# A change to a kernel

A Trainium2 kernel in raw Bass. Each change is traced through the code before it is run; then its result is given, and at the end why.

## The inputs

From the reference program:

~~~python
D_MODEL = 1024
BATCH = 1
SEQ = 128
DEPTH = 1
DEC_BATCH = 1
DEC_SEQ = 1024
PAST_LEN = 128
GRID_W = 64
D_MIX = D_MODEL
D_POOL = D_MIX // 2
POOL_WINDOWS = (2, 4, 8, 16)
POOL_GROUP = D_POOL // len(POOL_WINDOWS)
D_SSM = D_MIX - D_POOL
SSM_P = 16
SSM_G = D_SSM // SSM_P
SSM_N = 64
D_FF = 4 * D_MODEL
EPS = 1e-6
kernel_name = "hybrid_pool_s5_dit_prefix_step"
F32 = jnp.float32
_drawn_inputs = setup_inputs
def setup_inputs(seed: int = 0) -> dict:
    key = jax.random.key(seed)
    ks = iter(jax.random.split(key, 40))
    def nrm(shape, scale):
        return jax.random.normal(next(ks), shape, F32) * scale
    n_idx = jnp.arange(SSM_N, dtype=F32)
    return {
        "x_prompt": nrm((BATCH, SEQ, D_MODEL), 1.0),
        "x_sample": nrm((DEC_BATCH, DEC_SEQ, D_MODEL), 1.0),
        "state_ssm": nrm((DEC_BATCH, DEPTH, 2, SSM_G, SSM_N, 2), 0.3),
        "c": nrm((DEC_BATCH, D_MODEL), 1.0),
        "c_ctx": nrm((D_MODEL,), 1.0),
        "norm_mix": 1.0 + nrm((DEPTH, D_MODEL), 0.02),
        "norm_mlp": 1.0 + nrm((DEPTH, D_MODEL), 0.02),
        "w_ada": nrm((DEPTH, D_MODEL, 6 * D_MODEL), 0.5 * D_MODEL ** -0.5),
        "b_ada": nrm((DEPTH, 6 * D_MODEL), 0.02),
        "w_in": nrm((DEPTH, D_MODEL, D_MIX), D_MODEL ** -0.5),
        "w_out": nrm((DEPTH, D_MIX, D_MODEL), D_MIX ** -0.5),
        "pool_w": nrm((DEPTH, len(POOL_WINDOWS), POOL_GROUP, POOL_GROUP), POOL_GROUP ** -0.5),
        "pool_scale": 1.0 + nrm((DEPTH, D_POOL), 0.1),
        "ssm_a_re": -0.5 + nrm((DEPTH, 2, SSM_G, SSM_N), 0.01),
        "ssm_a_im": math.pi * n_idx + nrm((DEPTH, 2, SSM_G, SSM_N), 0.01),
        "ssm_log_dt": jax.random.uniform(next(ks), (DEPTH, 2, SSM_G), F32,
                                         math.log(1e-3), math.log(1e-1)),
        "ssm_b_re": nrm((DEPTH, 2, SSM_G, SSM_N, SSM_P), (0.5 / SSM_P) ** 0.5),
        "ssm_b_im": nrm((DEPTH, 2, SSM_G, SSM_N, SSM_P), (0.5 / SSM_P) ** 0.5),
        "ssm_c_re": nrm((DEPTH, 2, SSM_G, SSM_P, SSM_N), (0.5 / SSM_N) ** 0.5),
        "ssm_c_im": nrm((DEPTH, 2, SSM_G, SSM_P, SSM_N), (0.5 / SSM_N) ** 0.5),
        "ssm_d": nrm((DEPTH, SSM_G, SSM_P), 1.0),
        "ssm_w_glu": nrm((DEPTH, D_SSM, D_SSM), D_SSM ** -0.5),
        "w_mlp1": nrm((DEPTH, D_MODEL, D_FF), D_MODEL ** -0.5),
        "w_mlp2": nrm((DEPTH, D_FF, D_MODEL), D_FF ** -0.5),
        "norm_out": 1.0 + nrm((D_MODEL,), 0.02),
    }
def setup_inputs(seed=0):
    import zlib
    import numpy as np
    out = dict(_drawn_inputs(seed))
    spreads = {}
    factors = {'state_ssm': 4.738,
     'norm_mix': 3.119,
     'norm_mlp': 6.582,
     'pool_scale': 2.874,
     'ssm_a_re': 4.353,
     'ssm_c_re': 5.579,
     'ssm_c_im': 5.411,
     'norm_out': 2.856}
    for name, (base, spread) in spreads.items():
        noise = np.random.default_rng([zlib.crc32(name.encode()), seed]).standard_normal(out[name].shape)
        drawn = base * np.exp(spread * noise) if base else spread * noise
        out[name] = __import__('jax').numpy.asarray(drawn.astype(out[name].dtype))
    for name, factor in factors.items():
        out[name] = (out[name] * factor).astype(out[name].dtype)
    return out
~~~

## The kernel

This version passes the check below. Parts that the changes do not touch are left out, as marked.

~~~python
import concourse.bass as bass
from concourse import mybir
F32 = mybir.dt.float32
F32R = mybir.dt.float32r
ALU = mybir.AluOpType
ACT = mybir.ActivationFunctionType
P = 128
D = 1024
KB = D // P
LAT, CTX = 1024, 128
T = LAT + CTX
TT = T // P
TG = 384
NG = T // TG
L = 8
CL, CC = LAT // L, CTX // L
CH = CL + CC
G, N, SP = 32, 64, 16
Q = 2 * G
DFF = 4 * D
FC = 256
NFC = DFF // FC
ROWS, GW = 16, 64
EPS = 1e-6
MAGIC = 1.5 * 2.0 ** 23
TWO_PI = (6.28125, 1.93500518798828125e-3, 3.0199159819e-7)
PITCH = GW + 8
PADDED = 31 * PITCH + 8
CPAD = CTX + 16
KBYTE = 1024
RESERVED = 16 * KBYTE + 128
def build(nc, x_prompt, x_sample, state_ssm, c, c_ctx, norm_mix, norm_mlp, w_ada, b_ada, w_in, w_out, pool_w,
          pool_scale, ssm_a_re, ssm_a_im, ssm_log_dt, ssm_b_re, ssm_b_im, ssm_c_re, ssm_c_im, ssm_d,
          ssm_w_glu, w_mlp1, w_mlp2, norm_out, inv_count, y_prompt, y_sample, new_state):
    V, S, PE, GP = nc.vector, nc.scalar, nc.tensor, nc.gpsimd
    def at(name, shape, offset, dt=F32):
        return nc.alloc_sbuf_tensor_at(name, list(shape), dt, offset=offset)
    R_X, R_W, R_RAW, R_A, R_U, R_P, R_S, R_C = (RESERVED + k * 512 for k in (0, 144, 208, 240, 304, 340, 376, 395))
    XH = at("x_hi", [P, KB, T], R_X, F32R)
    XL = at("x_lo", [P, KB, T], R_X + 36 * KBYTE, F32R)
    WH = [at(f"w_hi{i}", [P, 1024], R_W + i * 8 * KBYTE, F32R) for i in range(4)]
    WL = [at(f"w_lo{i}", [P, 1024], R_W + i * 8 * KBYTE + 4 * KBYTE, F32R) for i in range(4)]
    RAW = [at(f"raw{i}", [P, 1024], R_RAW + i * 4 * KBYTE) for i in range(4)]
    XS = [at(f"x_tile{i}", [P, D], R_W + (16 + 4 * i) * KBYTE if i < 2 else R_A + 4 * (i - 1) * KBYTE) for i in range(TT)]
    B2 = at("b_bar_turned", [P, Q, SP], R_W + 24 * KBYTE)
    WB = at("to_state", [P, Q, P], R_A)
    SQ0 = at("square_dump0", [P, D], R_A)
    HT0 = [at(f"h_tile{i}", [P, KB, P], R_S + i * 4 * KBYTE) for i in range(2)]
    PROJ = [at(f"proj{i}", [P, T], R_U + 9 * KBYTE + i * 4608) for i in range(2)]
    POOL = at("pool_in", [P, 4, T], R_P)
    U = at("u_chunks", [P, G, CH], R_U)
    BX = at("b_re_im", [P, Q, SP], R_P)
    BY = at("b_im_re", [P, Q, SP], R_P + 4 * KBYTE)
# ... lines 54 to 56 left out
    def tiny(name, shape):
        n = 4
        for x in shape[1:]:
            n *= x
        small[0] += (n + 31) // 32 * 32
        return at(name, shape, small[0] - (n + 31) // 32 * 32)
    VEC = tiny("vector_rows", [36, P])
    LDT = tiny("log_dt", [Q, 1])
    DT = tiny("dt", [Q, 1])
    AR, AI, EX, TH, KT, RT = (tiny(n, [Q, N]) for n in ("a_re", "a_im", "growth", "angle", "turns", "rest"))
    SR, SH, C0, NR, DEN, RD = (tiny(n, [Q, N]) for n in ("sine", "half_sine", "cosine", "nom", "den", "rden"))
    M1, M2, M3, M4 = (tiny(f"m{i}", [Q, N]) for i in range(4))
    TAB = tiny("tables", [Q, 4, P])
    ZR, ZS, ZT, ZU = (tiny(n, [P, Q]) for n in ("z_re", "z_im_signed", "z_re_signed", "z_im_neg"))
    ZI = tiny("z_im", [P, Q])
    SGN = tiny("sign", [P, 1])
    TB = tiny("b_tmp", [P, Q, SP])
    TW = [tiny(f"to_state_tmp{i}", [P, G, SP]) for i in range(2)]
    PT = [tiny(f"pow_tmp{i}", [P, 4, Q]) for i in range(2)]
    assert small[0] <= R_P
    B1 = at("b_bar", [P, Q, SP], R_C)
    PR = at("pow_re", [P, L + 1, Q], R_C + 4096)
    PI = at("pow_im", [P, L + 1, Q], R_C + 6400)
    ID = at("identity", [P, P], R_C + 8704)
    AQ = at("a8_im_signed", [P, Q], R_C + 9216)
    FIN = at("ctx_final", [P, Q], R_C + 9472)
    ADA = [at(f"ada_cols{i}", [P, 2, KB], R_C + 9728 + 64 * i) for i in range(4)]
    COL = at("vector_cols", [P, 36], R_C + 9984)
    EPSB = at("eps", [P, 1], R_C + 10144)
    CSG = at("c_sign", [P, 1], R_C + 10176)
    ONE = at("ones", [1, 2], R_C + 10208)
    STAT = [at(f"stat{i}", [P, TT], R_S + 8192 + 64 * i) for i in range(3)]
    H = at("states", [P, 2, G, CH], R_X)
    CA = at("from_state", [P, Q, P], R_X + 36 * KBYTE)
    ROW2 = at("ada_row2", [2, 512], R_X + 68 * KBYTE)
# ... lines 92 to 94 left out
    PAD = [at(f"padded{i}", [P, PADDED + CPAD], o) for i, o in enumerate((R_W + 16 * KBYTE, R_S))]
    TP, TQ = (at(f"pair_{n}", [P, 2, 8, CH // 2], R_W + k * KBYTE) for n, k in (("p", 8), ("q", 13)))
    LOC = at("local", [P, G, P], R_W + 8 * KBYTE)
    o = R_W + 8 * KBYTE + 2 * 9536
    PS_, QS_, RS_ = (at(f"step_{n}", [P, 2, Q], o + 512 * k) for k, n in enumerate("pqr"))
    A2R, A2I = (at(f"a16_{n}", [P, Q], o + 4608 + 256 * k) for k, n in enumerate(("re", "im_signed")))
    DD = at("d_diag", [SP, G, SP], o + 1536)
    ST = at("state_rows", [Q, N, 2], o + 1536 + 2048)
    STR = at("state_rows_split", [Q, 2, N], o + 1536 + 2560)
    KK = at("kernels", [SP, G, 15, SP], R_A)
    CT = at("ca_tmp", [P, G, SP], R_A + 30 * KBYTE)
    EST = [at(f"pooled{i}", [P, TG], R_S + i * 1536) for i in range(2)]
    CS = at("c_rows", [P, 8, 3, N], R_X + 36 * KBYTE)
    PWS = at("pool_w_sb", [P, 4, P], R_S + 3072)
    INV = at("inv_count_b", [P, T], R_W + 16 * KBYTE + 9536)
    Y = at("y_chunks", [P, G, CH], R_P)
    ACC = at("acc", [P, TT, D], R_A)
    o3 = R_A + 36 * KBYTE
    YR = at("y_rows", [P, 4, T], o3)
    YH = at("y_hi", [P, 4, TG], o3 + 18 * KBYTE, F32R)
    YL = at("y_lo", [P, 4, TG], o3 + 24 * KBYTE, F32R)
    MP = at("pooled_rows", [P, 4, TG], o3 + 30 * KBYTE)
    SZ = [at(f"sigmoid{i}", [P, TG], o3 + 36 * KBYTE + 1536 * i) for i in range(2)]
    SO = at("ssm_out", [P, TG], o3 + 39 * KBYTE)
    GB = at("gate_b", [P, 2, D], R_C)
    FH = at("f_hi", [P, 2, T], o3, F32R)
    FL = at("f_lo", [P, 2, T], o3 + 9 * KBYTE, F32R)
    RL = [at(f"relu{i}", [P, TG], o3 + 18 * KBYTE + 1536 * i) for i in range(2)]
    FT = [at(f"f_tmp{i}", [P, TG], o3 + 21 * KBYTE + 1536 * i) for i in range(2)]
    BT = [at(f"gated{i}", [P, 512], o3 + 24 * KBYTE + 2048 * i) for i in range(4)]
    HT1 = [at(f"h1_tile{i}", [P, KB, P], o3 + 24 * KBYTE + i * 4 * KBYTE) for i in range(2)]
    XN = [at(f"xn_tile{i}", [P, D], o3 + 32 * KBYTE + i * 4 * KBYTE) for i in range(2)]
    NO = at("norm_out_b", [P, D], o3 + 32 * KBYTE)
    SQ = at("square_dump", [P, D], o3 + 36 * KBYTE)
    SQ1 = at("square_dump1", [P, D], o3 + 8 * KBYTE)
    BT3 = [at(f"gated3_{i}", [P, 512], o3 + 2048 * i) for i in range(4)]
    BANK = [nc.alloc_psum_tensor(f"bank{i}", [P, 512], F32) for i in range(8)]
    def scratch(name, shape):
        return nc.dram_tensor(name, shape, F32, kind="Internal").ap()
    UD, YD, MD = scratch("u_rows", (512, T)), scratch("ssm_rows", (512, T)), scratch("pool_rows", (512, T))
    GD = scratch("gates", (2, 2, D))
# ... lines 136 to 146 left out
    sem = {n: nc.alloc_semaphore(n) for n in names}
    s = type("Sems", (), sem)
    x_in = [s.xt0, s.xt1, s.xt2, s.xt3, s.xt4, s.xt5, s.xt6, s.xt7, s.xt8]
    N_ADA0, N_IN, N_ADA2, N_GLU, N_OUT = 16, 8, 32, 2, 8
    FIRST_IN = N_ADA0
    FIRST_ADA2 = FIRST_IN + N_IN
    FIRST_GLU = FIRST_ADA2 + N_ADA2
    FIRST_OUT = FIRST_GLU + N_GLU
    FIRST_MLP = FIRST_OUT + N_OUT
    raw_in = [s.raw0, s.raw1, s.raw2, s.raw3]
    PARTS = [1, 0, 2, 3, 4, 5]
    def raw_landed(eng, n):
        eng.wait_ge(raw_in[n % 4], 16 * (n // 4 + 1))
    def w_slot(w):
        return w % 2 if w < N_IN else (w - N_IN) % 4
    ada_v = w_ada[0].rearrange("(k p) n -> p k n", p=P)
    in_v = w_in[0].rearrange("(k p) n -> p k n", p=P)
    glu_v = ssm_w_glu[0].rearrange("(k p) n -> p k n", p=P)
    w1_v = w_mlp1[0].rearrange("(k p) n -> p k n", p=P)
    xs_v = x_sample[0].rearrange("(c j) d -> c j d", j=L)
    xp_v = x_prompt[0].rearrange("(c j) d -> j c d", j=L)
    ys_v = y_sample[0].rearrange("(c j) d -> c j d", j=L)
    yp_v = y_prompt[0].rearrange("(c j) d -> j c d", j=L)
    A_STRAIGHT = 96
    B_STRAIGHT = 72
    def turn_banks(t, odd):
        return (BANK[4], BANK[5]) if t % 2 == 0 else (BANK[odd], BANK[odd + 1])
    LAG = 3
    def grid(buf, r0, r1, shift=0):
        o = (r0 + 8) * PITCH + 8
        return buf[:, o:o + (r1 - r0) * PITCH].rearrange("p (r c) -> p r c", c=PITCH)[:, :, shift:shift + GW]
    def ctx(buf, lo, hi):
        return buf[:, PADDED + 8 + lo:PADDED + 8 + hi]
    def pool_window(dve, tt, then, copy, gi):
        w = 2 << gi
        dve.wait_ge(s.pad_zero, 2 * gi + 2)
        dve.wait_ge(s.ev_act, 3 * gi + 3)
        a_, b_ = PAD
        lat_in = POOL[:, gi, 0:LAT].rearrange("p (r c) -> p r c", c=GW)
        then(copy(grid(a_, 0, ROWS), lat_in))
        then(copy(ctx(a_, 0, CTX), POOL[:, gi, LAT:T]))
        first, last = 8 * PITCH + 8, (8 + ROWS - 1) * PITCH + 8 + GW
# ... lines 189 to 211 left out
    def lat_j3(ap):
        return ap.rearrange("p (j c) -> p j c", c=CL)
    uds = [s.ud_w0, s.ud_w1, s.ud_w2, s.ud_w3]
    @block.sync
    def _(sp):
        def free(n):
            m = n - 4
            if m < 0:
                return
            if m < FIRST_IN:
                sp.wait_ge(s.ada_used, m + 1)
            elif m < FIRST_ADA2:
                sp.wait_ge(s.w_split, m - FIRST_IN + 1)
            elif m < FIRST_GLU:
                sp.wait_ge(s.ada_used, N_ADA0 + m - FIRST_ADA2 + 1)
            else:
                sp.wait_ge(s.w_split, N_IN + m - FIRST_GLU + 1)
        def load(n, dst, src):
            free(n)
            sp.dma_start(dst, src).then_inc(raw_in[n % 4], 16)
        def load_ada(n, i):
            part, k = PARTS[i // KB], i % KB
            load(n, RAW[n % 4][:], ada_v[:, k, part * D:(part + 1) * D])
# ... lines 235 to 263 left out
        for i in range(2):
            n = FIRST_OUT + i
            load(n, RAW[n % 4][:], w_out[0, i * P:(i + 1) * P, :])
        sp.wait_ge(s.ev_act, 84)
        yd = YD.rearrange("(g p) t -> p g t", p=SP)
        for j in range(L):
            src = Y[j * SP:(j + 1) * SP, :, :]
            sp.dma_start(yd[:, :, j * CL:(j + 1) * CL], src[:, :, 0:CL]).then_inc(s.yd_w, 16)
            sp.dma_start(yd[:, :, LAT + j * CC:LAT + (j + 1) * CC], src[:, :, CL:CH]).then_inc(s.yd_w, 16)
        sp.wait_ge(s.yd_w, 16 * 16)
        yds = YD.rearrange("(k p) t -> p k t", p=P)
        for g, q in enumerate((s.yr0, s.yr1, s.yr2)):
            sp.dma_start(YR[:, :, g * TG:(g + 1) * TG], yds[:, :, g * TG:(g + 1) * TG]).then_inc(q, 16)
        sp.wait_ge(s.fin_ready, 1)
        sp.dma_start(new_state[0, 0].rearrange("d g n r -> (d g) (n r)"), ST[:].rearrange("q n r -> q (n r)")).then_inc(s.fin_out, 16)
        sp.wait_ge(s.md_w0, 16 * 6)
        sp.wait_ge(s.md_w1, 16 * 6)
        mds = MD.rearrange("(k p) t -> p k t", p=P)
        for g in range(NG):
            if g:
                sp.wait_ge(s.mix_pool, g)
            sp.dma_start(MP[:], mds[:, :, g * TG:(g + 1) * TG]).then_inc(s.mp_in, 16)
            if g == 0:
                sp.dma_start(ACC[:, 0:L, :], xs_v).then_inc(s.acc_in, 16)
                for j in range(L):
                    sp.dma_start(ACC[j * CC:(j + 1) * CC, L, :], xp_v[j]).then_inc(s.acc_in, 16)
        for i in range(2, N_OUT):
            n = FIRST_OUT + i
            load(n, RAW[n % 4][:], w_out[0, i * P:(i + 1) * P, :])
        with sp.Fori(0, NFC) as ch:
            for i in range(4):
                n = FIRST_MLP + i
                sp.wait_ge(s.w_split, ch * 4 + (N_IN + n - 4 - FIRST_GLU + 1))
                if i < 2:
                    dst, src = RAW[n % 4][:].rearrange("p (k f) -> p k f", k=4), w1_v[:, 4 * i:4 * i + 4, bass.ds(ch * FC, FC)]
# ... lines 299 to 311 left out
    def _(gp):
        GP.memset(ID[:], 0.0).then_inc(s.id_zero, 1)
        gp.wait_ge(s.id_zero, 1)
        GP.affine_select(out=ID[:], in_=ID[:], compare_op=ALU.not_equal, fill=1.0, base=0, pattern=[[-1, P]],
                         channel_multiplier=1).then_inc(s.id_ready, 1)
# ... lines 317 to 328 left out
        def window_setup(gi):
            if gi:
                gp.wait_ge(s.pooled, gi)
            for i in range(2):
                GP.memset(PAD[i][:], 0.0).then_inc(s.pad_zero, 1)
                gp.wait_ge(s.pad_zero, 2 * gi + i + 1)
            gp.dma_start(INV[:], inv_count[gi].partition_broadcast(P)).then_inc(s.inv_in, 16)
# ... lines 336 to 343 left out
        for d in range(2):
            for j in range(L):
# ... lines 346 to 356 left out
                gp.wait_ge(s.ca, 2 * n)
                GP.tensor_tensor(out, out, CT[:], ALU.add).then_inc(s.ca_ready, 1)
        gp.wait_ge(s.ca_ready, 2 * L)
        gp.wait_ge(s.dd_in, 16)
        GP.tensor_tensor(DD[:], DD[:], ID[0:SP, 0:SP].unsqueeze(1).to_broadcast([SP, G, SP]), ALU.mult).then_inc(s.dd_ready, 1)
        gp.wait_ge(s.kk_ready, 16)
        gp.wait_ge(s.filled, 4)
        kv = KK[:].rearrange("p g e c -> p g (e c)")
        for j in range(L):
            gp.dma_start(LOC[j * SP:(j + 1) * SP, :, :], kv[:, :, (L - 1 - j) * SP:(L - 1 - j) * SP + P]).then_inc(s.loc_in, 16)
        gp.wait_ge(s.gates_w, 16 * 2 * 2)
        gp.wait_ge(s.cx_h, 1)
        gp.dma_start(GB[:].rearrange("p a d -> p (a d)"), GD[0].rearrange("a d -> (a d)").partition_broadcast(P)).then_inc(s.gb_in, 16)
        gp.wait_ge(s.acc_in, 16 * (L + 1))
        for i in range(B_STRAIGHT):
            o_ = i % 18
            gp.wait_ge(s.ev_dve, i + 1)
            a = ACC[:, o_ // 2, (o_ % 2) * 512:(o_ % 2) * 512 + 512]
            if i:
                gp.wait_ge(s.acc, i)
            GP.tensor_tensor(a, a, BT3[i % 4][:], ALU.add).then_inc(s.acc, 1)
        gp.wait_ge(s.ev_dve, B_STRAIGHT)
        gp.dma_start(GB[:].rearrange("p a d -> p (a d)"), GD[1].rearrange("a d -> (a d)").partition_broadcast(P)).then_inc(s.gb_in, 16)
        gp.wait_ge(s.tr, 2 * TT)
        gp.dma_start(NO[:], norm_out.partition_broadcast(P)).then_inc(s.no_in, 16)
        with gp.Fori(0, NFC) as ch:
            for i in range(18):
                gp.wait_ge(s.ev_dve, ch * 18 + (B_STRAIGHT + i + 1))
                gp.wait_ge(s.acc, ch * 18 + (B_STRAIGHT + i))
                a = ACC[:, i // 2, (i % 2) * 512:(i % 2) * 512 + 512]
                GP.tensor_tensor(a, a, BT[i % 4][:], ALU.add).then_inc(s.acc, 1)
    @block.scalar
    def _(act):
# ... lines 390 to 409 left out
        def stats(t, src, dump, base):
            S.activation(dump, src, ACT.Square, accum_out=STAT[0][:, t:t + 1]).then_inc(s.sq, 1)
            act.wait_ge(s.sq, base + t + 1)
            S.activation(STAT[1][:, t:t + 1], STAT[0][:, t:t + 1], ACT.Sqrt, bias=EPSB[:], scale=1.0 / D).then_inc(s.root, 1)
        def affine(t, ht, ada, base):
            cond = 0 if t < L else 1
            act.wait_ge(s.tr, base + t + 1)
            if base + t >= 2:
                act.wait_ge(s.h_lo, base + t - 1)
            for k in range(4, KB):
                S.activation(ht[t % 2][:, k, :], turn_banks(t, 6 if base else 2)[1][:, (k - 4) * P:(k - 3) * P], ACT.Identity,
                             scale=ADA[ada][:, cond, k:k + 1], bias=ADA[ada + 1][:, cond, k:k + 1]).then_inc(s.aff_a, 1)
        def round_hi(t, ht, base):
            act.wait_ge(s.aff_a, 4 * (base + t + 1))
            act.wait_ge(s.aff_d, 4 * (base + t + 1))
            S.activation(XH[:, :, t * P:(t + 1) * P], ht[t % 2][:], ACT.Copy).then_inc(s.h_hi, 1)
        def split_hi(w, n):
            raw_landed(act, n)
            if w < N_IN:
                if w >= 2:
                    act.wait_ge(s.mm_act, 3 * (w - 1))
            elif w < N_IN + 4:
                act.wait_ge(s.mm_act, 84)
                if w == N_IN + 2:
                    act.wait_ge(s.fin_out, 16)
            elif w < N_IN + 6:
                act.wait_ge(s.mm_act, A_STRAIGHT)
            else:
                act.wait_ge(s.mm_dve, 18 * ((w - N_IN - 4) // 2))
            S.activation(WH[w_slot(w)][:], RAW[n % 4][:], ACT.Copy).then_inc(s.w_hi, 1)
        act.wait_ge(s.tabs, 2)
        for t in range(TT):
# ... lines 442 to 444 left out
        for part in range(2):
            for hf in range(2):
                act.wait_ge(s.ada_mm, part + 1)
                if n_row:
                    act.wait_ge(s.ada_cols, n_row)
                S.activation(ROW0[:], BANK[2 * part + hf][0:2, :], ACT.Copy).then_inc(s.row_ready, 1)
                n_row += 1
        for t in range(TT):
# ... lines 453 to 538 left out
        def map_out(i, a):
            gi, g = i // NG, i % NG
            act.wait_ge(s.mm_act, a + 1)
            if i >= 2:
                act.wait_ge(mdw[i % 2], 16 * (i // 2))
            S.activation(EST[i % 2][:], BANK[a % 4][:, 0:TG], ACT.Copy, scale=COL[:, 32 + gi:33 + gi]).then_inc(s.ev_act, 1)
            act.wait_ge(s.ev_act, a + 1)
            act.dma_start(MD[gi * P:(gi + 1) * P, g * TG:(g + 1) * TG], EST[i % 2][:]).then_inc(mdw[i % 2], 16)
        for i in range(4 * NG):
            map_out(i, a)
            a += 1
        act.wait_ge(s.mm_act, 68)
        for b in range(16):
            act.wait_ge(s.mm_act, a + 1)
            S.activation(Y[:, 2 * b:2 * b + 2, :].rearrange("p g c -> p (g c)"), BANK[a % 4][:, 0:2 * CH], ACT.Gelu_apprx_tanh)\
             .then_inc(s.ev_act, 1)
            a += 1
        for w in range(2):
            split_hi(N_IN + w, FIRST_GLU + w)
        for g, q in enumerate((s.yr0, s.yr1, s.yr2)):
            act.wait_ge(q, 16)
            if g:
                act.wait_ge(s.mm_act, 84 + 4 * g)
            S.activation(YH[:], YR[:, :, g * TG:(g + 1) * TG], ACT.Copy).then_inc(s.y_split_hi, 1)
            act.wait_ge(s.mp_in, 16 * (g + 1))
            S.activation(XH[:, 0:4, g * TG:(g + 1) * TG], MP[:], ACT.Copy).then_inc(s.mix_hi, 1)
            for m in range(4):
                act.wait_ge(s.mm_act, a + 1)
                if a - 84 >= 2:
                    act.wait_ge(s.so, a - 84 - 1)
                S.activation(SZ[a % 2][:], BANK[a % 4][:, 0:TG], ACT.Sigmoid).then_inc(s.ev_act, 1)
                a += 1
            if g == 0:
                for w in range(2, 4):
                    split_hi(N_IN + w, FIRST_GLU + w)
        assert a == A_STRAIGHT
        for w in range(4, N_GLU + N_OUT + 2):
            split_hi(N_IN + w, FIRST_GLU + w)
        W1 = N_IN + N_GLU + N_OUT
        for t in range(1, TT + LAG):
            u = t - 1
            if u < TT:
                act.wait_ge(s.acc, B_STRAIGHT - 18 + 2 * (u + 1))
                stats(u, ACC[:, u, :], SQ1[:], TT)
            if t >= LAG:
                affine(t - LAG, HT1, 2, TT)
                round_hi(t - LAG, HT1, TT)
        def w_hi_loop(ch, i, ahead):
            w, n = W1 + i + 4 * ahead, FIRST_MLP + i + 4 * ahead
            act.wait_ge(raw_in[n % 4], ch * 16 + 16 * (n // 4 + 1))
            if i >= 2:
                act.wait_ge(s.mm_dve, ch * 18 + B_STRAIGHT)
            else:
                act.wait_ge(s.mm_act, ch * 6 + (A_STRAIGHT + 6))
            S.activation(WH[w_slot(w)][:], RAW[n % 4][:], ACT.Copy).then_inc(s.w_hi, 1)
        def act_chunk(ch, last=False):
            for i in range(6):
                if i in (2, 3):
                    w_hi_loop(ch, i, 0)
                act.wait_ge(s.mm_act, ch * 6 + (A_STRAIGHT + i + 1))
                if i >= 2:
                    act.wait_ge(s.f_ready, ch * 6 + (i - 1))
                S.activation(RL[i % 2][:], BANK[i % 4][:, 0:TG], ACT.Relu).then_inc(s.ev_act, 1)
            if not last:
                for i in range(2):
                    w_hi_loop(ch, i, 1)
# ... lines 605 to 613 left out
    def _(dve):
        count = [0]
        def then(ins):
            count[0] += 1
            ins.then_inc(s.dve, 1)
            dve.wait_ge(s.dve, count[0])
        tt, ts, stt = V.tensor_tensor, V.tensor_scalar, V.scalar_tensor_tensor
# ... lines 621 to 678 left out
        def zq(z):
            return z[:].unsqueeze(2).to_broadcast([P, Q, SP])
# ... lines 681 to 700 left out
        def normed(t, src, dst, base):
            dve.wait_ge(s.root, base + t + 1)
            then(V.reciprocal(STAT[2][:, t:t + 1], STAT[1][:, t:t + 1]))
            ts(dst, src, STAT[2][:, t:t + 1], None, ALU.mult).then_inc(s.xn, 1)
        def affine(t, ht, ada, base):
            cond = 0 if t < L else 1
            dve.wait_ge(s.tr, base + t + 1)
            if base + t >= 2:
                dve.wait_ge(s.h_lo, base + t - 1)
            for k in range(4):
                ts(ht[t % 2][:, k, :], turn_banks(t, 6 if base else 2)[0][:, k * P:(k + 1) * P], ADA[ada][:, cond, k:k + 1],
                   ADA[ada + 1][:, cond, k:k + 1], ALU.mult, ALU.add).then_inc(s.aff_d, 1)
        def round_lo(t, ht, base):
            dve.wait_ge(s.h_hi, base + t + 1)
            tt(XL[:, :, t * P:(t + 1) * P], ht[t % 2][:], XH[:, :, t * P:(t + 1) * P].bitcast(F32), ALU.subtract).then_inc(s.h_lo, 1)
        def split_lo(w, n):
            dve.wait_ge(s.w_hi, w + 1)
            tt(WL[w_slot(w)][:], RAW[n % 4][:], WH[w_slot(w)][:].bitcast(F32), ALU.subtract).then_inc(s.w_split, 1)
        def ada_scale(dst, cols, norm, hf):
            for cond in range(2):
                then(stt(dst[:, cond, 4 * hf:4 * hf + 4], cols[:, cond, :], 1.0,
                         COL[:, norm + 4 * hf:norm + 4 * hf + 4], ALU.add, ALU.mult))
# ... lines 723 to 784 left out
        def at_slot(v, i):
            return v[:, :, :, bass.ds(i, 1)] if not isinstance(i, int) else v[:, :, :, i:i + 1]
# ... lines 787 to 818 left out
        then(tt(fin, fin, ps, ALU.add))
        tt(fin, fin, qs, ALU.add).then_inc(s.cx_h, 1)
        dve.wait_ge(s.acts, 4 + 64 + 4)
        for cond in range(2):
            then(stt(ADA[2][:, cond, :], ADA[2][:, cond, :], 1.0, COL[:, 24:32], ALU.add, ALU.mult))
        dve.wait_ge(s.fin_mm, 1)
        dve.wait_ge(s.h0_mm, 1)
        V.tensor_copy(ST[:], BANK[6][0:Q, 0:P].rearrange("q (r n) -> q n r", r=2)).then_inc(s.fin_ready, 1)
        for w in range(2):
            split_lo(N_IN + w, FIRST_GLU + w)
        a = 0
        for g in range(NG):
            cols = slice(g * TG, (g + 1) * TG)
            dve.wait_ge(s.y_split_hi, g + 1)
            tt(YL[:], YR[:, :, cols], YH[:].bitcast(F32), ALU.subtract).then_inc(s.y_split, 1)
            dve.wait_ge(s.mix_hi, g + 1)
            tt(XL[:, 0:4, cols], MP[:], XH[:, 0:4, cols].bitcast(F32), ALU.subtract).then_inc(s.mix_pool, 1)
            for m in range(4):
                dve.wait_ge(s.ev_act, 84 + a + 1)
                if a:
                    dve.wait_ge(s.mix_ready, a)
                tt(SO[:], SZ[a % 2][:], YR[:, m, cols], ALU.mult).then_inc(s.so, 1)
                dve.wait_ge(s.so, a + 1)
                then(V.tensor_copy(XH[:, 4 + m, cols], SO[:]))
                tt(XL[:, 4 + m, cols], SO[:], XH[:, 4 + m, cols].bitcast(F32), ALU.subtract).then_inc(s.mix_ready, 1)
                a += 1
            if g == 0:
                for w in range(2, 4):
                    split_lo(N_IN + w, FIRST_GLU + w)
        dve.wait_ge(s.gb_in, 16)
        dve.wait_ge(s.mix_ready, 12)
        def gate_out(i):
            o_ = i % 18
            if o_ in (2, 8):
                w = 4 + 2 * (i // 18) + (0 if o_ == 2 else 1)
                split_lo(N_IN + w, FIRST_GLU + w)
            cond = 0 if o_ // 2 < L else 1
            dve.wait_ge(s.mm_dve, i + 1)
            if i >= 4:
                dve.wait_ge(s.acc, i - 3)
            tt(BT3[i % 4][:], BANK[i % 4][:], GB[:, cond, (o_ % 2) * 512:(o_ % 2) * 512 + 512], ALU.mult).then_inc(s.ev_dve, 1)
        for i in range(B_STRAIGHT - 18):
            gate_out(i)
        W1 = N_IN + N_GLU + N_OUT
        for t in range(TT + LAG):
# ... lines 864 to 876 left out
        def lo_loop(ch, i, ahead):
            w, n = W1 + i + 4 * ahead, FIRST_MLP + i + 4 * ahead
            dve.wait_ge(s.w_hi, ch * 4 + (w + 1))
            tt(WL[w_slot(w)][:], RAW[n % 4][:], WH[w_slot(w)][:].bitcast(F32), ALU.subtract).then_inc(s.w_split, 1)
        def square(ch, i):
            g, m = i // 2, i % 2
            cols = slice(g * TG, (g + 1) * TG)
            dve.wait_ge(s.ev_act, ch * 6 + (A_STRAIGHT + i + 1))
            dve.wait_ge(s.mm_dve, ch * 18 + (B_STRAIGHT - 18 + 6 * (g + 1)))
            if i >= 2:
                dve.wait_ge(s.f_ready, ch * 6 + (i - 1))
            tt(FT[i % 2][:], RL[i % 2][:], RL[i % 2][:], ALU.mult).then_inc(s.sqr, 1)
            dve.wait_ge(s.sqr, ch * 12 + (2 * i + 1))
            V.tensor_copy(FH[:, m, cols], FT[i % 2][:]).then_inc(s.sqr, 1)
            dve.wait_ge(s.sqr, ch * 12 + (2 * i + 2))
            tt(FL[:, m, cols], FT[i % 2][:], FH[:, m, cols].bitcast(F32), ALU.subtract).then_inc(s.f_ready, 1)
        def gate(ch, i):
            cond = 0 if i // 2 < L else 1
            dve.wait_ge(s.mm_dve, ch * 18 + (B_STRAIGHT + i + 1))
            dve.wait_ge(s.acc, ch * 18 + (B_STRAIGHT + max(i - 3, 0)))
            tt(BT[i % 4][:], BANK[(6 + i) % 4][:], GB[:, cond, (i % 2) * 512:(i % 2) * 512 + 512], ALU.mult).then_inc(s.ev_dve, 1)
        dve.wait_ge(s.gb_in, 32)
        def chunk(ch, last=False):
            for i in range(6):
                square(ch, i)
                if i in (3, 4):
                    lo_loop(ch, i - 1, 0)
            for i in range(18):
                gate(ch, i)
                if not last and i in (2, 6):
                    lo_loop(ch, 0 if i == 2 else 1, 1)
                if last and i >= 5 and i % 2 == 1:
                    final(i // 2 - 2)
        def final(t):
            dve.wait_ge(s.root, 2 * TT + t + 1)
            then(V.reciprocal(STAT[2][:, t:t + 1], STAT[1][:, t:t + 1]))
            stt(ACC[:, t, :], ACC[:, t, :], STAT[2][:, t:t + 1], NO[:], ALU.mult, ALU.mult).then_inc(s.y_final, 1)
# ... lines 914 to 920 left out
    def _(pe):
        mm = PE.matmul
        def three(out, stat, mov, first, last):
            (sh_, sl), (mh, ml) = stat, mov
            mm(out, sh_, mh, start=first, stop=False)
            mm(out, sh_, ml, start=False, stop=False)
            return mm(out, sl, mh, start=False, stop=last)
# ... lines 928 to 930 left out
        def ada_unit(n, banks, k):
            raw_landed(pe, n)
            cv = COL[:, 0:16].rearrange("p (a k) -> p a k", a=2)[:, :, k]
            for hf in range(2):
                last = mm(BANK[banks[hf]][0:2, :], cv, RAW[n % 4][:, hf * 512:hf * 512 + 512], start=(k == 0), stop=False)
            last.then_inc(s.ada_used, 1)
# ... lines 937 to 956 left out
        def turn_tile(t, src, base):
            pe.wait_ge(s.xn, base + t + 1)
            if t >= 2:
                pe.wait_ge(s.aff_d, 4 * (base + t - 1))
                pe.wait_ge(s.aff_a, 4 * (base + t - 1))
            for k in range(KB):
                last = PE.transpose(turn_banks(t, 6 if base else 2)[k // 4][:, (k % 4) * P:(k % 4 + 1) * P], src[:, k * P:(k + 1) * P], ID[:])
            last.then_inc(s.tr, 1)
# ... lines 965 to 967 left out
        def bank_free(a):
            if a >= 4:
                pe.wait_ge(s.ev_act, a - 3)
            else:
                pe.wait_ge(s.row_ready, a + 1)
# ... lines 973 to 1078 left out
        for b in range(16):
            pe.wait_ge(s.filled, b // 4 + 1)
            bank_free(a)
            for i in range(2):
# ... lines 1083 to 1087 left out
                last = mm(o[:, CL:CH], CA[:, G + g, :], H[:, 1, g, CH - 1:CL - 1:-1], start=False, stop=True,
                          skip_group_check=True)
            last.then_inc(s.mm_act, 1)
            a += 1
        pe.wait_ge(s.cx_h, 1)
        PE.transpose(BANK[6][0:Q, 0:P], FIN[:], ID[:]).then_inc(s.fin_mm, 1)
        pe.wait_ge(s.w_split, N_IN + 2)
        for g in range(NG):
            pe.wait_ge(s.y_split, g + 1)
            for m in range(4):
                bank_free(a)
                for k in range(4):
                    wh = WH[k // 2][:].rearrange("p (k f) -> p k f", k=2)[:, k % 2, m * P:(m + 1) * P]
                    wl = WL[k // 2][:].rearrange("p (k f) -> p k f", k=2)[:, k % 2, m * P:(m + 1) * P]
                    last = three(BANK[a % 4][:, 0:TG], (wh, wl), (YH[:, k, :], YL[:, k, :]), k == 0, k == 3)
                last.then_inc(s.mm_act, 1)
                a += 1
        def out_pair(b, t):
            for n in range(2):
                o_ = 18 * b + 2 * t + n
                if b == 0:
                    pe.wait_ge(s.mix_pool, t // 3 + 1)
                if b == 2:
                    pe.wait_ge(s.mix_ready, 4 * (t // 3 + 1))
                if o_ < 4:
                    pe.wait_ge(s.ev_act, A_STRAIGHT - 3 + o_)
                else:
                    pe.wait_ge(s.ev_dve, o_ - 3)
                for r in range(2):
                    k, w = 2 * b + r, w_slot(N_IN + N_GLU + 2 * b + r)
                    last = three(BANK[o_ % 4][:], (XH[:, k, t * P:(t + 1) * P], XL[:, k, t * P:(t + 1) * P]),
                                 (WH[w][:, n * 512:n * 512 + 512], WL[w][:, n * 512:n * 512 + 512]), r == 0, r == 1)
                last.then_inc(s.mm_dve, 1)
        for b in range(3):
            pe.wait_ge(s.w_split, N_IN + N_GLU + 2 * b + 2)
            for t in range(TT):
                out_pair(b, t)
        W1 = N_IN + N_GLU + N_OUT
        def hidden(ch, outs):
            for i in outs:
                g, m = i // 2, i % 2
                if i < 4:
                    pe.wait_ge(s.ev_dve, ch * 18 + (B_STRAIGHT - 3 + i))
                else:
                    pe.wait_ge(s.ev_act, ch * 6 + (A_STRAIGHT + i - 3))
                pe.wait_ge(s.h_lo, TT + 3 * (g + 1))
                for k in range(KB):
# ... lines 1135 to 1170 left out
_INS = ["x_prompt", "x_sample", "state_ssm", "c", "c_ctx", "norm_mix", "norm_mlp", "w_ada", "b_ada", "w_in", "w_out",
        "pool_w", "pool_scale", "ssm_a_re", "ssm_a_im", "ssm_log_dt", "ssm_b_re", "ssm_b_im", "ssm_c_re", "ssm_c_im",
        "ssm_d", "ssm_w_glu", "w_mlp1", "w_mlp2", "norm_out"]
_OUTS = [(1, CTX, D), (1, LAT, D), (1, 1, 2, G, N, 2)]
def _inverse_counts():
    import numpy as np
    def span(n, w):
        t = np.arange(n)
        return np.clip(t + w // 2, 0, n) - np.clip(t - w // 2, 0, n)
    out = np.empty((4, T), np.float32)
    for i in range(4):
        w = 2 << i
        out[i, :LAT] = (1.0 / np.outer(span(ROWS, w), span(GW, w))).ravel()
        out[i, LAT:] = 1.0 / span(CTX, w)
    return out
def kernel(**inputs):
    import numpy as np
    import concourse.bacc as bacc
    from concourse.bass_utils import run_bass_kernel_spmd
    nc = bacc.Bacc("TRN2", target_bir_lowering=False, num_devices=1)
    arrays = {f"in_{n}": np.ascontiguousarray(inputs[n]) for n in _INS}
    arrays["in_inv_count"] = _inverse_counts()
    args = [nc.dram_tensor(n, a.shape, mybir.dt.from_np(a.dtype), kind="ExternalInput").ap() for n, a in arrays.items()]
    outs = [nc.dram_tensor(f"out_{i}", shape, F32, kind="ExternalOutput").ap() for i, shape in enumerate(_OUTS)]
    build(nc, *args, *outs)
    r = run_bass_kernel_spmd(nc, [arrays], core_ids=[0])
    return tuple(r.results[0][f"out_{i}"] for i in range(len(_OUTS)))
~~~

## The check

Each version is built for the chip and then run in the instruction-level simulator with its race detector on. The run must end, and the outputs must be finite and agree with the reference within bounds. A version can fail by a data race, a semaphore race, a deadlock, NaN or inf, wrong values, a read of memory that it has not written, or a refusal by the build. The simulator fills memory that was never written with NaN and refuses most reads of bytes that still belong to an earlier tile. The race detector takes semaphore waits and drains, with what follows from them, as order. Queue order serves between TensorE's matmuls and transposes, except in the row-tile case below; on another engine it does not order a compute instruction's write after an earlier compute instruction's read, whatever the distance. It also counts as data races, when nothing orders them, two engines on one PSUM bank and 32-partition quadrant, reads included; two matmuls from different row tiles of one tiling mode into one bank and quadrant; and two Pool instructions in which different Q7 cores both read or both write the same 16 partitions, the cores being counted from each operand's start partition. A wait on an engine's compute instruction covers its earlier compute instructions. Most reads of SBUF or PSUM bytes last written under another tensor's name are refused, padding included.

## Change 1, to the kernel above

~~~diff
--- before.py
+++ after.py
@@ -113,9 +113,10 @@
     YR = at("y_rows", [P, 4, T], o3)
     YH = at("y_hi", [P, 4, TG], o3 + 18 * KBYTE, F32R)
     YL = at("y_lo", [P, 4, TG], o3 + 24 * KBYTE, F32R)
-    MP = at("pooled_rows", [P, 4, TG], o3 + 30 * KBYTE)
-    SZ = [at(f"sigmoid{i}", [P, TG], o3 + 36 * KBYTE + 1536 * i) for i in range(2)]
-    SO = at("ssm_out", [P, TG], o3 + 39 * KBYTE)
+    MP = at("pooled_rows", [P, 4, TG], R_S + 3072)
+    STO = at("state_out", [Q, N, 2], R_S + 9216)
+    SZ = [at(f"sigmoid{i}", [P, TG], o3 + 30 * KBYTE + 1536 * i) for i in range(2)]
+    SO = at("ssm_out", [P, TG], o3 + 33 * KBYTE)
     GB = at("gate_b", [P, 2, D], R_C)
     FH = at("f_hi", [P, 2, T], o3, F32R)
     FL = at("f_lo", [P, 2, T], o3 + 9 * KBYTE, F32R)
@@ -123,11 +124,11 @@
     FT = [at(f"f_tmp{i}", [P, TG], o3 + 21 * KBYTE + 1536 * i) for i in range(2)]
     BT = [at(f"gated{i}", [P, 512], o3 + 24 * KBYTE + 2048 * i) for i in range(4)]
     HT1 = [at(f"h1_tile{i}", [P, KB, P], o3 + 24 * KBYTE + i * 4 * KBYTE) for i in range(2)]
-    XN = [at(f"xn_tile{i}", [P, D], o3 + 32 * KBYTE + i * 4 * KBYTE) for i in range(2)]
+    XN = [at(f"xn_tile{i}", [P, D], o3 + i * 4 * KBYTE) for i in range(2)]
     NO = at("norm_out_b", [P, D], o3 + 32 * KBYTE)
     SQ = at("square_dump", [P, D], o3 + 36 * KBYTE)
     SQ1 = at("square_dump1", [P, D], o3 + 8 * KBYTE)
-    BT3 = [at(f"gated3_{i}", [P, 512], o3 + 2048 * i) for i in range(4)]
+    BT3 = [at(f"gated3_{i}", [P, 512], R_S + 3072 + 2048 * i) for i in range(3)]
     BANK = [nc.alloc_psum_tensor(f"bank{i}", [P, 512], F32) for i in range(8)]
     def scratch(name, shape):
         return nc.dram_tensor(name, shape, F32, kind="Internal").ap()
@@ -158,7 +159,10 @@
     def raw_landed(eng, n):
         eng.wait_ge(raw_in[n % 4], 16 * (n // 4 + 1))
     def w_slot(w):
-        return w % 2 if w < N_IN else (w - N_IN) % 4
+        if w < N_IN:
+            return w % 2
+        v = w - N_IN
+        return v % 4 if v < 4 else (v + 2) % 4
     ada_v = w_ada[0].rearrange("(k p) n -> p k n", p=P)
     in_v = w_in[0].rearrange("(k p) n -> p k n", p=P)
     glu_v = ssm_w_glu[0].rearrange("(k p) n -> p k n", p=P)
@@ -169,6 +173,11 @@
     yp_v = y_prompt[0].rearrange("(c j) d -> j c d", j=L)
     A_STRAIGHT = 96
     B_STRAIGHT = 72
+    def y_split(g):
+        if g == NG - 1:
+            return YH[:], YL[:]
+        cols = slice((g + 1) * TG, (g + 2) * TG)
+        return XH[:, 4:KB, cols], XL[:, 4:KB, cols]
     def turn_banks(t, odd):
         return (BANK[4], BANK[5]) if t % 2 == 0 else (BANK[odd], BANK[odd + 1])
     LAG = 3
@@ -264,6 +273,11 @@
         for i in range(2):
             n = FIRST_OUT + i
             load(n, RAW[n % 4][:], w_out[0, i * P:(i + 1) * P, :])
+        sp.wait_ge(s.loc_in, 16 * L)
+        sp.wait_ge(s.ca_ready, 2 * L)
+        sp.dma_start(ACC[:, 0:L, :], xs_v).then_inc(s.acc_in, 16)
+        for j in range(L):
+            sp.dma_start(ACC[j * CC:(j + 1) * CC, L, :], xp_v[j]).then_inc(s.acc_in, 16)
         sp.wait_ge(s.ev_act, 84)
         yd = YD.rearrange("(g p) t -> p g t", p=SP)
         for j in range(L):
@@ -275,18 +289,7 @@
         for g, q in enumerate((s.yr0, s.yr1, s.yr2)):
             sp.dma_start(YR[:, :, g * TG:(g + 1) * TG], yds[:, :, g * TG:(g + 1) * TG]).then_inc(q, 16)
         sp.wait_ge(s.fin_ready, 1)
-        sp.dma_start(new_state[0, 0].rearrange("d g n r -> (d g) (n r)"), ST[:].rearrange("q n r -> q (n r)")).then_inc(s.fin_out, 16)
-        sp.wait_ge(s.md_w0, 16 * 6)
-        sp.wait_ge(s.md_w1, 16 * 6)
-        mds = MD.rearrange("(k p) t -> p k t", p=P)
-        for g in range(NG):
-            if g:
-                sp.wait_ge(s.mix_pool, g)
-            sp.dma_start(MP[:], mds[:, :, g * TG:(g + 1) * TG]).then_inc(s.mp_in, 16)
-            if g == 0:
-                sp.dma_start(ACC[:, 0:L, :], xs_v).then_inc(s.acc_in, 16)
-                for j in range(L):
-                    sp.dma_start(ACC[j * CC:(j + 1) * CC, L, :], xp_v[j]).then_inc(s.acc_in, 16)
+        sp.dma_start(new_state[0, 0].rearrange("d g n r -> (d g) (n r)"), STO[:].rearrange("q n r -> q (n r)")).then_inc(s.fin_out, 16)
         for i in range(2, N_OUT):
             n = FIRST_OUT + i
             load(n, RAW[n % 4][:], w_out[0, i * P:(i + 1) * P, :])
@@ -367,6 +370,13 @@
         gp.wait_ge(s.gates_w, 16 * 2 * 2)
         gp.wait_ge(s.cx_h, 1)
         gp.dma_start(GB[:].rearrange("p a d -> p (a d)"), GD[0].rearrange("a d -> (a d)").partition_broadcast(P)).then_inc(s.gb_in, 16)
+        gp.wait_ge(s.md_w0, 16 * 6)
+        gp.wait_ge(s.md_w1, 16 * 6)
+        mds = MD.rearrange("(k p) t -> p k t", p=P)
+        for g in range(NG):
+            if g:
+                gp.wait_ge(s.mix_pool, g)
+            gp.dma_start(MP[:], mds[:, :, g * TG:(g + 1) * TG]).then_inc(s.mp_in, 16)
         gp.wait_ge(s.acc_in, 16 * (L + 1))
         for i in range(B_STRAIGHT):
             o_ = i % 18
@@ -374,7 +384,7 @@
             a = ACC[:, o_ // 2, (o_ % 2) * 512:(o_ % 2) * 512 + 512]
             if i:
                 gp.wait_ge(s.acc, i)
-            GP.tensor_tensor(a, a, BT3[i % 4][:], ALU.add).then_inc(s.acc, 1)
+            GP.tensor_tensor(a, a, BT3[i % 3][:], ALU.add).then_inc(s.acc, 1)
         gp.wait_ge(s.ev_dve, B_STRAIGHT)
         gp.dma_start(GB[:].rearrange("p a d -> p (a d)"), GD[1].rearrange("a d -> (a d)").partition_broadcast(P)).then_inc(s.gb_in, 16)
         gp.wait_ge(s.tr, 2 * TT)
@@ -428,14 +438,14 @@
             if w < N_IN:
                 if w >= 2:
                     act.wait_ge(s.mm_act, 3 * (w - 1))
+            elif w == N_IN:
+                act.wait_ge(s.mm_act, 68)
             elif w < N_IN + 4:
                 act.wait_ge(s.mm_act, 84)
-                if w == N_IN + 2:
-                    act.wait_ge(s.fin_out, 16)
-            elif w < N_IN + 6:
+            elif w in (N_IN + 6, N_IN + 7):
                 act.wait_ge(s.mm_act, A_STRAIGHT)
             else:
-                act.wait_ge(s.mm_dve, 18 * ((w - N_IN - 4) // 2))
+                act.wait_ge(s.mm_dve, 18 * max((w - N_IN - 4) // 2, 1))
             S.activation(WH[w_slot(w)][:], RAW[n % 4][:], ACT.Copy).then_inc(s.w_hi, 1)
         act.wait_ge(s.tabs, 2)
         for t in range(TT):
@@ -547,32 +557,31 @@
         for i in range(4 * NG):
             map_out(i, a)
             a += 1
-        act.wait_ge(s.mm_act, 68)
+        split_hi(N_IN, FIRST_GLU)
         for b in range(16):
             act.wait_ge(s.mm_act, a + 1)
             S.activation(Y[:, 2 * b:2 * b + 2, :].rearrange("p g c -> p (g c)"), BANK[a % 4][:, 0:2 * CH], ACT.Gelu_apprx_tanh)\
              .then_inc(s.ev_act, 1)
             a += 1
-        for w in range(2):
+        for w in range(1, 4):
             split_hi(N_IN + w, FIRST_GLU + w)
+        for g in range(NG):
+            act.wait_ge(s.mp_in, 16 * (g + 1))
+            S.activation(XH[:, 0:4, g * TG:(g + 1) * TG], MP[:], ACT.Copy).then_inc(s.mix_hi, 1)
         for g, q in enumerate((s.yr0, s.yr1, s.yr2)):
             act.wait_ge(q, 16)
-            if g:
-                act.wait_ge(s.mm_act, 84 + 4 * g)
-            S.activation(YH[:], YR[:, :, g * TG:(g + 1) * TG], ACT.Copy).then_inc(s.y_split_hi, 1)
-            act.wait_ge(s.mp_in, 16 * (g + 1))
-            S.activation(XH[:, 0:4, g * TG:(g + 1) * TG], MP[:], ACT.Copy).then_inc(s.mix_hi, 1)
+            S.activation(y_split(g)[0], YR[:, :, g * TG:(g + 1) * TG], ACT.Copy).then_inc(s.y_split_hi, 1)
+        for w in range(4, 6):
+            split_hi(N_IN + w, FIRST_GLU + w)
+        for g in range(NG):
             for m in range(4):
                 act.wait_ge(s.mm_act, a + 1)
                 if a - 84 >= 2:
                     act.wait_ge(s.so, a - 84 - 1)
                 S.activation(SZ[a % 2][:], BANK[a % 4][:, 0:TG], ACT.Sigmoid).then_inc(s.ev_act, 1)
                 a += 1
-            if g == 0:
-                for w in range(2, 4):
-                    split_hi(N_IN + w, FIRST_GLU + w)
         assert a == A_STRAIGHT
-        for w in range(4, N_GLU + N_OUT + 2):
+        for w in range(6, N_GLU + N_OUT + 2):
             split_hi(N_IN + w, FIRST_GLU + w)
         W1 = N_IN + N_GLU + N_OUT
         for t in range(1, TT + LAG):
@@ -821,18 +830,37 @@
         dve.wait_ge(s.acts, 4 + 64 + 4)
         for cond in range(2):
             then(stt(ADA[2][:, cond, :], ADA[2][:, cond, :], 1.0, COL[:, 24:32], ALU.add, ALU.mult))
+        split_lo(N_IN, FIRST_GLU)
         dve.wait_ge(s.fin_mm, 1)
-        dve.wait_ge(s.h0_mm, 1)
-        V.tensor_copy(ST[:], BANK[6][0:Q, 0:P].rearrange("q (r n) -> q n r", r=2)).then_inc(s.fin_ready, 1)
-        for w in range(2):
+        V.tensor_copy(STO[:], BANK[6][0:Q, 0:P].rearrange("q (r n) -> q n r", r=2)).then_inc(s.fin_ready, 1)
+        for w in range(1, 4):
+            split_lo(N_IN + w, FIRST_GLU + w)
+        for g in range(NG):
+            cols = slice(g * TG, (g + 1) * TG)
+            dve.wait_ge(s.mix_hi, g + 1)
+            tt(XL[:, 0:4, cols], MP[:], XH[:, 0:4, cols].bitcast(F32), ALU.subtract).then_inc(s.mix_pool, 1)
+        def gate_out(i):
+            o_ = i % 18
+            if o_ in (2, 8) and i >= 18:
+                w = 4 + 2 * (i // 18) + (0 if o_ == 2 else 1)
+                split_lo(N_IN + w, FIRST_GLU + w)
+            cond = 0 if o_ // 2 < L else 1
+            dve.wait_ge(s.mm_dve, i + 1)
+            if i >= 3:
+                dve.wait_ge(s.acc, i - 2)
+            tt(BT3[i % 3][:], BANK[i % 4][:], GB[:, cond, (o_ % 2) * 512:(o_ % 2) * 512 + 512], ALU.mult).then_inc(s.ev_dve, 1)
+        dve.wait_ge(s.gb_in, 16)
+        for i in range(18):
+            gate_out(i)
+            if i in (11, 14, 17):
+                g = (i - 11) // 3
+                dve.wait_ge(s.y_split_hi, g + 1)
+                tt(y_split(g)[1], YR[:, :, g * TG:(g + 1) * TG], y_split(g)[0].bitcast(F32), ALU.subtract).then_inc(s.y_split, 1)
+        for w in range(4, 6):
             split_lo(N_IN + w, FIRST_GLU + w)
         a = 0
         for g in range(NG):
             cols = slice(g * TG, (g + 1) * TG)
-            dve.wait_ge(s.y_split_hi, g + 1)
-            tt(YL[:], YR[:, :, cols], YH[:].bitcast(F32), ALU.subtract).then_inc(s.y_split, 1)
-            dve.wait_ge(s.mix_hi, g + 1)
-            tt(XL[:, 0:4, cols], MP[:], XH[:, 0:4, cols].bitcast(F32), ALU.subtract).then_inc(s.mix_pool, 1)
             for m in range(4):
                 dve.wait_ge(s.ev_act, 84 + a + 1)
                 if a:
@@ -842,22 +870,7 @@
                 then(V.tensor_copy(XH[:, 4 + m, cols], SO[:]))
                 tt(XL[:, 4 + m, cols], SO[:], XH[:, 4 + m, cols].bitcast(F32), ALU.subtract).then_inc(s.mix_ready, 1)
                 a += 1
-            if g == 0:
-                for w in range(2, 4):
-                    split_lo(N_IN + w, FIRST_GLU + w)
-        dve.wait_ge(s.gb_in, 16)
-        dve.wait_ge(s.mix_ready, 12)
-        def gate_out(i):
-            o_ = i % 18
-            if o_ in (2, 8):
-                w = 4 + 2 * (i // 18) + (0 if o_ == 2 else 1)
-                split_lo(N_IN + w, FIRST_GLU + w)
-            cond = 0 if o_ // 2 < L else 1
-            dve.wait_ge(s.mm_dve, i + 1)
-            if i >= 4:
-                dve.wait_ge(s.acc, i - 3)
-            tt(BT3[i % 4][:], BANK[i % 4][:], GB[:, cond, (o_ % 2) * 512:(o_ % 2) * 512 + 512], ALU.mult).then_inc(s.ev_dve, 1)
-        for i in range(B_STRAIGHT - 18):
+        for i in range(18, B_STRAIGHT - 18):
             gate_out(i)
         W1 = N_IN + N_GLU + N_OUT
         for t in range(TT + LAG):
@@ -1091,17 +1104,6 @@
             a += 1
         pe.wait_ge(s.cx_h, 1)
         PE.transpose(BANK[6][0:Q, 0:P], FIN[:], ID[:]).then_inc(s.fin_mm, 1)
-        pe.wait_ge(s.w_split, N_IN + 2)
-        for g in range(NG):
-            pe.wait_ge(s.y_split, g + 1)
-            for m in range(4):
-                bank_free(a)
-                for k in range(4):
-                    wh = WH[k // 2][:].rearrange("p (k f) -> p k f", k=2)[:, k % 2, m * P:(m + 1) * P]
-                    wl = WL[k // 2][:].rearrange("p (k f) -> p k f", k=2)[:, k % 2, m * P:(m + 1) * P]
-                    last = three(BANK[a % 4][:, 0:TG], (wh, wl), (YH[:, k, :], YL[:, k, :]), k == 0, k == 3)
-                last.then_inc(s.mm_act, 1)
-                a += 1
         def out_pair(b, t):
             for n in range(2):
                 o_ = 18 * b + 2 * t + n
@@ -1110,7 +1112,9 @@
                 if b == 2:
                     pe.wait_ge(s.mix_ready, 4 * (t // 3 + 1))
                 if o_ < 4:
-                    pe.wait_ge(s.ev_act, A_STRAIGHT - 3 + o_)
+                    pe.wait_ge(s.ev_act, 81 + o_)
+                elif 18 <= o_ < 22:
+                    pe.wait_ge(s.ev_act, A_STRAIGHT - 3 + o_ % 4)
                 else:
                     pe.wait_ge(s.ev_dve, o_ - 3)
                 for r in range(2):
@@ -1118,7 +1122,25 @@
                     last = three(BANK[o_ % 4][:], (XH[:, k, t * P:(t + 1) * P], XL[:, k, t * P:(t + 1) * P]),
                                  (WH[w][:, n * 512:n * 512 + 512], WL[w][:, n * 512:n * 512 + 512]), r == 0, r == 1)
                 last.then_inc(s.mm_dve, 1)
-        for b in range(3):
+        pe.wait_ge(s.w_split, N_IN + N_GLU + 2)
+        for t in range(TT):
+            out_pair(0, t)
+        pe.wait_ge(s.w_split, N_IN + 2)
+        for g in range(NG):
+            pe.wait_ge(s.y_split, g + 1)
+            yh, yl = y_split(g)
+            for m in range(4):
+                if a < 88:
+                    pe.wait_ge(s.ev_dve, 15 + (a + 2) % 4)
+                else:
+                    bank_free(a)
+                for k in range(4):
+                    wh = WH[k // 2][:].rearrange("p (k f) -> p k f", k=2)[:, k % 2, m * P:(m + 1) * P]
+                    wl = WL[k // 2][:].rearrange("p (k f) -> p k f", k=2)[:, k % 2, m * P:(m + 1) * P]
+                    last = three(BANK[a % 4][:, 0:TG], (wh, wl), (yh[:, k], yl[:, k]), k == 0, k == 3)
+                last.then_inc(s.mm_act, 1)
+                a += 1
+        for b in range(1, 3):
             pe.wait_ge(s.w_split, N_IN + N_GLU + 2 * b + 2)
             for t in range(TT):
                 out_pair(b, t)
~~~

### Trace

1. Hunks in order.
 - Layout: MP moves to R_S+3072 (6 KiB); new STO at R_S+9216 (512 B); SZ to o3+30K, SO to o3+33K; XN to o3+0 and +4K; BT3 becomes three 2 KiB slots at R_S+3072.
 - `w_slot`: v>=4 maps to (v+2)%4. New `y_split(g)` stages g=0,1 in XH/XL[:, 4:8] of column group g+1, and g=2 in YH/YL.
 - sync: ACC loads move ahead of `ev_act 84`, behind `loc_in` and `ca_ready`; STO goes out; MP loads leave.
 - gpsimd: MP loads arrive; BT3 index becomes %3.
 - scalar: split_hi waits and order change.
 - vector: STO, mix splits, gate_out(0..17), y splits at 11, 14, 17.
 - tensor: out_pair(0) precedes the GLU; bank waits change.

2. Region sizes. The offsets are k*512: R_S = 376 → 188 KiB, R_C = 395 → 197.5 KiB, so R_S holds 9.5 KiB = 9728 B. MP spans 3072..9216 and STO 9216..9728, which ends exactly at R_C. STAT sits at R_S+8192, +8256, +8320, 36 B each, inside MP's third part (8192..9216). BT3 spans 3072..9216 and also covers STAT.
 Are the STAT bytes live while MP or BT3 is? The first stats phase ends before the mixing phase. The second begins with `stats(u, ACC[:, u, :], SQ1[:], TT)` behind `s.acc >= B_STRAIGHT - 18 + 2*(u+1)`, so 56 for u=0.

3. BT3 against STAT, slot by slot. Slot 2 is R_S+7168..9216, containing STAT[0..2]. gate_out(i) writes slot i%3. In b=3, i = 54..71, slot 2 is written for i = 56, 59, 62, 65, 68, 71. BT3 is [P,512], so every write covers all 2048 B, bytes 1024..1188 of the slot among them.
 Scalar stats(0) waits for acc >= 56, meaning adds 0..55 are finished, then writes STAT[0][:,0:1] at R_S+8192. Does anything order vector's gate_out(56), which writes the same bytes? It waits for `mm_dve 57` and `acc 54`. Neither carries stats(0).
 The printed vector loop is `for i in range(18, B_STRAIGHT - 18): gate_out(i)`, giving 18..53; the rest of the loop `for t in range(TT + LAG)` is left out, and gate_out(54..71) must lie there, since ev_dve has to reach 72.

4. Order inside that loop. Scalar's t starts at 1 and does stats(t-1) once acc is 54+2t. Vector at t presumably does gate_out(54+2t), gate_out(55+2t), then normed of an earlier tile. For t=0 that is i=54,55; for t=1, i=56,57. Whatever the arrangement, stats(0) needs adds 54 and 55 only. A vector wait on `s.root` for tile 0 occurs in normed, which must precede the turned tile 0, and LAG=3 places affine of tile 0 at t=3.
 If normed(0) came before gate_out(56), it would order stats(0) before that write, but the data question remains: STAT[2][:,0:1] and STAT[1] of tile 0 would be overwritten only after use. For all such writes to be harmless, each stats(u) must complete before the following slot 2 write, and each slot 2 write must precede stats needing it. stats(u) fires on acc 56+2u, while gate_out(56+2u) needs only acc 54+2u, so the two are concurrent unless vector waits for root between them. Scalar writes STAT[0][:,u] then reads it for Sqrt.

5. Would the Gpsimd read of slot 2 also meet this? Add 56 reads all of BT3[2] at R_S+7168..9216. stats(0) waits acc>=56 only (adds 0..55). Add 56 waits `ev_dve 57` and `acc 56`. Stats(0)'s write at R_S+8192 against add 56's read: nothing printed orders the write after the read. If gate_out(56) precedes stats(0) in time, the add reads a corrupted column at BT3[2][:,256], or a read of bytes last written as stat0 is refused. If vector waits for root of tile 0 before gate_out(56), then those two are ordered. Next stats(1) waits acc>=58, which covers add 56 and 57. Next slot 2 write is i=59, which belongs with tile 2's pair (58,59); stats(1) must be done first again. normed(t) in the omitted loop would have to run before each next pair's gate, though scalar begins at t=1 with u=t-1, suggesting vector at t does the pair for t and then normed(t-1). Under that form gate_out(56,57) at t=1 comes before normed(0), and the race stands.

6. The alternative form, normed(t-1) before pair t, gives vector an order: root tile 0 → gate_out(56). The writes then are ordered, and final contents are not needed after normed. But `normed` itself has STAT[2] written by vector under `then`, then `ts` reads it with `.then_inc(s.xn)` and no wait; gate_out(56) would overwrite STAT[2] on the same engine after that read, with no order unless through tr. That write after an earlier read is unordered on a vector queue by the check's rule. Gate_out(56) waits acc 54 and mm_dve 57, neither following xn(0). So both forms race at the STAT bytes.

7. MP/BT3 overlap. gate_out(0) writes BT3[0] over MP. MP's readers are scalar Copy and vector tt for g=2; `gate_out` waits mm_dve 1, and out_pair t=0 waits `mix_pool 1` only. The vector read of MP for g=2 precedes on the same queue. gate_out(0) may write R_S+3072..5120 while tt of g=2 is finishing: mm_dve>=1 needs mix_pool>=1, not 3. Is there another path? `w_split N_IN+N_GLU+2` = 12 needs split_lo(N_IN+4), (N_IN+5).

8. Those splits follow: vector runs `for w in range(4, 6): split_lo` after gate_out(0..17), whereas w_split starts at 8 (N_IN), +w 0..3 → 12. N_IN+N_GLU+2 = 12, so w=2,3 suffice; no cycle. Those splits come before the mix loop on vector, so mm_dve 1 implies nothing about mix_pool 3. gb_in 16 waits for GB[0], issued by gpsimd before the MP loads. Hence the read `tt(XL.., MP[:], ..)` at g=2 and the write BT3[0] have no semaphore between them: a same-engine write after read the check counts. For i=0, acc waits are absent. This one is on printed lines only.

9. Remaining places. w_slot: v=4,5 → slots 2,3... v=4 → 6%4=2, v=5 → 3, after mm_dve 18, when slots 2,3 (v=2,3) are consumed; v=6,7 → 0,1 after mm_act 96, GLU done. Banks: o_<4 waits ev_act 81..84, the last Gelu evictions of banks 0..3; 18..21 wait ev_act 93+o_%4 = 95,96,93,94; a=94 is bank 2=o_ 18, matches. a<88: a=84 is bank 0, waits ev_dve 15+2=17, i=16, bank 0; correct. y staging in XH group g+1: SO for group 1 overwrites it after mm_act of groups 0, through ev_act 89. These close.
 RAW refills: n=FIRST_OUT+2 waits w_split 11, available. No deadlock shows.

10. Forecast. The printed pair, vector's last MP read against gate_out(0)'s BT3[0] write, is unordered on any schedule, and the STAT overlap under BT3[2] adds a second unordered set. Both are data races, and no hang or build refusal comes ahead of them.

Verdict before the run: it fails with a data race (chance of passing: 8 in 100).

### Result

The version failed with a data race.

~~~text
RaceCondition: Single-core race (core 0)
READ(u_chunks_80) without proper synchronization with prior op WRITE(acc_160) that updates acc_in to 32, but this READ only waited on acc_in >= 0. The prior op is SDMA packets on HWDGE queue of SP (qSPDynamicHW) engines 0,1,2,3,4,5,6,7,8,9,10,11,12,13,14,15 (#98 on engine 0).
Prior Instruction I-356 :  SP DMACopy out=[dt.float32@acc_160_set+8192:[[9216, 16], [1, 1024]]] in=[dt.float32@in_x_prompt_set:[[8192, 16], [1, 1024]]] queue=qSPDynamicHW mode=Copy oob_is_err=True cce_op=AluOpType.bypass single_packet=False ant_dge_precooked=True  update:S[acc_in]+=16
Current Instruction I-5128 :  PE Matmult wait:S[ev_act]>=65 out=[dt.float32@bank0_set:[[512, 128], [1, 144]]] in=[dt.float32@u_chunks_80_set:[[4608, 128], [1, 144]], dt.float32@local_143_set:[[4096, 128], [1, 128]]] start_tensor_calc=True stop_tensor_calc=False tile_size=(128, 128) tile_position=(0, 0) 
~~~

## Trying a fix

The message pairs SP's write of `acc` at element 8192, `ACC[:, L, :]`, with PE's read of `u_chunks`; 32 belongs to `acc_in`. ACC runs from R_A for 36 KiB, but `U` begins at R_U, 32 KiB after R_A. The prompt tile therefore covers `U` groups 0 to 7. The hoisted `xp_v` loop waits for `loc_in` and `ca_ready`, not for the matmuls that read `U`. Those loads must follow `ev_act` 84; the sample load ends at R_U and can stay. Steps 3 and 7 found two more overlaps: STAT needs bytes outside BT3, and BT3 needs `mix_pool` 3. Dropping the `fin_out` wait also leaves WH[3] over `PS_` and `QS_` likely unordered after the final-state sums, so that split needs `cx_h`.

~~~diff
--- before.py
+++ after.py
@@ -86,5 +86,5 @@
     CSG = at("c_sign", [P, 1], R_C + 10176)
     ONE = at("ones", [1, 2], R_C + 10208)
-    STAT = [at(f"stat{i}", [P, TT], R_S + 8192 + 64 * i) for i in range(3)]
+    STAT = [at(f"stat{i}", [P, TT], R_C + 10240 + 64 * i) for i in range(3)]
     H = at("states", [P, 2, G, CH], R_X)
     CA = at("from_state", [P, Q, P], R_X + 36 * KBYTE)
@@ -277,7 +277,7 @@
         sp.wait_ge(s.ca_ready, 2 * L)
         sp.dma_start(ACC[:, 0:L, :], xs_v).then_inc(s.acc_in, 16)
+        sp.wait_ge(s.ev_act, 84)
         for j in range(L):
             sp.dma_start(ACC[j * CC:(j + 1) * CC, L, :], xp_v[j]).then_inc(s.acc_in, 16)
-        sp.wait_ge(s.ev_act, 84)
         yd = YD.rearrange("(g p) t -> p g t", p=SP)
         for j in range(L):
@@ -443,4 +443,6 @@
             elif w < N_IN + 4:
                 act.wait_ge(s.mm_act, 84)
+                if w == N_IN + 3:
+                    act.wait_ge(s.cx_h, 1)
             elif w in (N_IN + 6, N_IN + 7):
                 act.wait_ge(s.mm_act, A_STRAIGHT)
@@ -851,4 +853,5 @@
             tt(BT3[i % 3][:], BANK[i % 4][:], GB[:, cond, (o_ % 2) * 512:(o_ % 2) * 512 + 512], ALU.mult).then_inc(s.ev_dve, 1)
         dve.wait_ge(s.gb_in, 16)
+        dve.wait_ge(s.mix_pool, NG)
         for i in range(18):
             gate_out(i)
~~~

Each Gelu eviction up to 84 follows its matmul, so the prompt loads come after every read of `U`, and `acc_in` still totals 144. The added waits look back at work that needs nothing later, so no cycle appears. STAT ends at R_C+10432, below the 224 KiB top at R_C+10624. The main risks are a left-out tensor in those bytes, and an unordered access in left-out lines to the early WH[0] or the moved XN. Chance of passing: 75 in 100.

The patched version passed the check.

The run confirms the four edits together; none was tested alone, and the patched version was not run on a chip. It cures the fault. The eight prompt loads no longer overlap the 16 output batches, while the sample load stays early. The `cx_h` wait and the free bytes for STAT rest on guesses at left-out lines. "STAT ends at R_C+10432" is off: its last tile starts at 10368 and holds 36 B, so it ends at 10404.

## Why change 1 failed

The deciding rule is the check's: two accesses to the same bytes, at least one of them a write, need an order, whatever the tensors are called. Before the change the `xp_v` loads stood behind `ev_act` 84 on SP, and scalar reaches that count only after `mm_act` 84. The Trainium skill's architecture overview likewise calls unsynchronised concurrent access to the same memory a real hazard. A chip could feed prompt rows into the matmuls (not run).

The trace in hindsight. The forecast was right, but it did not name the race that was reported: step 1 noted "ACC loads move ahead of `ev_act 84`", yet no step placed row `L` of `ACC` over `U`.

Step 2 calls bytes 8192..9216 "MP's third part"; they lie in the fourth of its four 1536 B rows, which starts at R_S+7680. Step 7 says 12 "needs split_lo(N_IN+4), (N_IN+5)"; it needs splits only up to N_IN+3, as step 8 corrected. Step 9 says "n=FIRST_OUT+2 waits w_split 11"; m = FIRST_GLU gives 8 + 0 + 1 = 9. Its closing of the weight slots also missed the dropped `fin_out` wait: `WH[3]` covers 24 to 28 KiB past `R_W`, while `PS_` and `QS_` start 27264 B and 27776 B past it, and the printed lines do not place `mm_act 84` after `cx_h`.

Steps 4 to 6 rest on the left-out vector loop. The overlap of `STAT` with `BT3[2]` is real, but the order of their uses is unseen. The unordered MP read and `BT3[0]` write of step 8 follow from printed lines. The patched version orders or separates all three, but its pass does not show that any of them would have been reported alone.

To carry over. When a load is hoisted ahead of a wait in a kernel with fixed offsets, compute the byte range of each slice it writes, find every tensor sharing those bytes, and check that the remaining waits follow each one's last use, read or write, that comes before the load.
